# A change to a kernel

A Trainium2 kernel in raw Bass. Each change is traced through the code before it is run; then its result is given, and at the end why.

## The inputs

From the reference program:

~~~python
D_MODEL = 1024
BATCH = 1
SEQ = 1024
DEPTH = 1
DEC_BATCH = 8
DEC_SEQ = 8
PAST_LEN = 8192
PAGE_SIZE = 128
D_LRU = D_MODEL // 2
LRU_HEADS = 8
LRU_HD = D_LRU // LRU_HEADS
LRU_CONV = 4
LRU_C = 8.0
D_SC = D_MODEL // 4
SC_CONV = 3
MEM_HEADS = 4
MEM_HD = (D_MODEL // 4) // MEM_HEADS
D_MEM = MEM_HEADS * MEM_HD
N_MEM = 256
D_MIX = D_LRU + D_SC + D_MEM
D_IN = 2 * D_LRU + 3 * D_SC + D_MEM
PEER_HEADS = 8
N_KEYS = 128
N_EXPERTS = N_KEYS * N_KEYS
PEER_DK = 256
PEER_TOPK = 16
PEER_BLOCK = 128
LN_EPS = 1e-5
RMS_EPS = 1e-6
DEEPNORM_ALPHA = (2.0 * DEPTH) ** 0.25
DEEPNORM_BETA = (8.0 * DEPTH) ** -0.25
kernel_name = 'hymba_rglru_shortconv_peer_step'
~~~

The reference program's inputs, by name, type and shape:

~~~text
x_prompt: float32 [1, 1024, 1024]
x_sample: float32 [8, 8, 1024]
mem_prompt: float32 [1, 256, 1024]
cache_mem_k: float32 [1, 8, 256, 4, 64]
cache_mem_v: float32 [1, 8, 256, 4, 64]
state_lru_conv: float32 [1, 8, 3, 512]
state_lru_h: float32 [1, 8, 512]
state_sc_conv: float32 [1, 8, 2, 256]
w_in: float32 [1, 1024, 2048]
lru_conv_w: float32 [1, 4, 512]
lru_conv_b: float32 [1, 512]
w_rg_a: float32 [1, 8, 64, 64]
b_rg_a: float32 [1, 512]
w_rg_x: float32 [1, 8, 64, 64]
b_rg_x: float32 [1, 512]
lru_lambda: float32 [1, 512]
sc_conv_w: float32 [1, 3, 256]
w_mem_kv: float32 [1, 1024, 512]
g_lru: float32 [1, 512]
g_sc: float32 [1, 256]
g_mem: float32 [1, 256]
w_out: float32 [1, 1024, 1024]
ln1_g: float32 [1, 1024]
ln1_b: float32 [1, 1024]
peer_wq: float32 [1, 1024, 2048]
peer_keys: float32 [1, 8, 2, 128, 128]
peer_u: float32 [1, 16384, 1024]
peer_v: float32 [1, 16384, 1024]
ln2_g: float32 [1, 1024]
ln2_b: float32 [1, 1024]
~~~

## The kernel

This version passes the check below. Parts that the changes do not touch are left out, as marked.

~~~python
import numpy as np
import concourse.bass as bass
from concourse import mybir
F32 = mybir.dt.float32
U32 = mybir.dt.uint32
ALU = mybir.AluOpType
ACT = mybir.ActivationFunctionType
AX = mybir.AxisListType
P = 128
D = 1024
KD = D // P
SEQ, SB, SS = 1024, 8, 8
NS = SB * SS
NT = SEQ + NS
NTD = NT + NS
BLOCKS = [(0, 384), (384, 384), (768, 320)]
LASTP = SEQ - 768
D_LRU, D_SC, D_MEM = 512, 256, 256
CL, CS, CM = D_LRU // P, D_SC // P, D_MEM // P
HD, MH, NM = 64, 4, 256
MC = NM // P
LRU_CONV, SC_CONV = 4, 3
PH, DK, NK, TOPK = 8, 128, 128, 16
SIDES = 2 * PH
SLOTS = PH * TOPK
TILES = SEQ // P
GRP = TOPK
RING = 8
DIAGS = 4
ALPHA = 2.0 ** 0.25
LN_EPS, RMS_EPS = 1e-5, 1e-6
LRU_C = 8.0
LOW = -3.0e38
PARAMS = [("conv_w", LRU_CONV * CL), ("conv_b", CL), ("b_a", CL), ("b_x", CL), ("lam", CL),
          ("sc_w", SC_CONV * CS), ("g", CL + CS + CM), ("h0", CL * SB)]
PCOL, NPAR = {}, 0
# ... lines 37 to 39 left out
STATES = [("conv_p", CL * 3), ("h_p", CL), ("sc_p", CS * 2), ("conv_s", CL * SB * 3), ("h_s", CL * SB),
          ("sc_s", CS * SB * 2)]
SCOL, NST = {}, 0
# ... lines 43 to 46 left out
    def __init__(self, arena, at):
        self.arena, self.at = arena, at
    def take(self, cols):
        a = self.arena[:, self.at:self.at + cols]
        self.at += cols
        return a
class Chain:
    def __init__(self, eng, sem):
        self.eng, self.sem, self.n = eng, sem, 0
    def did(self, ins):
        ins.then_inc(self.sem, 1)
        self.n += 1
        return self.n
    def wait(self):
        self.eng.wait_ge(self.sem, self.n)
    def link(self, ins):
        self.did(ins)
        self.wait()
    def restart(self):
        self.eng.sem_clear(self.sem)
        self.n = 0
def build(nc, A, O):
    ctx = []
    def sem(name):
        s = nc.semaphore(name)
        ctx.append(s)
        return s.__enter__()
    def sb(name, shape, dt=F32):
        t = nc.sbuf_tensor(name, shape, dt)
        ctx.append(t)
        return t.__enter__()
    ARENA = 50432
    arena_t = sb("arena", [P, ARENA])
    arena = arena_t[:, :]
# ... lines 81 to 92 left out
    wkv = m.take(KD * 2 * D_MEM).rearrange("p (k n) -> p k n", k=KD)
    ring = [arena[:, w.at + i * 2 * D:w.at + (i + 1) * 2 * D] for i in range(RING)]
    b = Carver(arena, r.at)
    kvp = b.take(MC * 2 * D_MEM)
# ... lines 97 to 115 left out
    ln_v = ln.rearrange("p (i n) -> p i n", i=4)
    keysT = c.take(SIDES * NK)
    n = Carver(arena, c.at)
    xt = [n.take(D) for _ in range(2)]
    x1o = [n.take(D) for _ in range(2)]
    x1To = [n.take(D) for _ in range(2)]
    wst = [c.take(KD * DK) for _ in range(2)]
    x1c = c.take(D)
    x1n = c.take(D)
    x1Tn = c.take(D).rearrange("p (k t) -> p k t", k=KD)
    junk = [c.take(D) for _ in range(2)]
    diag = [c.take(P) for _ in range(DIAGS)]
    qTs = [c.take(P) for _ in range(2)]
    cand = [c.take(TOPK * TOPK) for _ in range(2)]
    onehot = c.take(TOPK * TOPK)
    sk1, sk2 = c.take(NK), c.take(NK)
    yout = c.take(D)
    x1T0 = yout.rearrange("p (k t) -> p k t", k=KD)
    assert max(x.at for x in (r, a, b, c, n)) <= ARENA, [x.at for x in (r, a, b, c, n)]
    consts = sb("consts", [P, 3 * P + TOPK])
    ident, fold, ones = (consts[:, i * P:(i + 1) * P] for i in range(3))
    iota16 = consts[:, 3 * P:3 * P + TOPK]
    par = sb("par", [P, NPAR])
    hb = sb("hb", [P, 8 * CL])
    st = sb("st", [P, NST])
    scst = sb("scst", [P, CS * SB * 2])
    cvst = sb("cvst", [P, CL * SB * 3])
    zero = sb("zero", [P, P])
    small = sb("small", [P, 64])
    eps = sb("eps", [P, 2])
    bst = sb("bst", [P, 12])
    mv = sb("mv", [P, 4])
    val = sb("val", [P, 2 * TOPK])
    idx = sb("idx", [P, 2 * TOPK], U32)
    idxf = sb("idxf", [P, 2 * TOPK])
    top = sb("top", [P, TOPK])
    ci = sb("ci", [P, TOPK], U32)
    ch = sb("ch", [P, 2 * TOPK], U32)
    ef = sb("ef", [P, 2 * TOPK])
    eu = sb("eu", [P, TOPK], U32)
    idx_w = sb("idx_w", [P, 2 * SLOTS], U32)
    sc_n = sb("sc_n", [P, SLOTS])
    ga_c = sb("ga_c", [P, SLOTS])
    ex = sb("ex", [P, SLOTS])
    den = sb("den", [P, 2 * PH])
    ibuf = [sb(f"ibuf{i}", [P, RING], U32) for i in range(2)]
    gbuf = sb("gbuf", [P, GRP])
    acts = sb("acts", [P, GRP])
    gel = sb("gel", [P, GRP])
    pt = nc.psum_tensor("ps", [P, 8 * 512], F32)
    ctx.append(pt)
    ps = pt.__enter__()
    bank = [ps[:, i * 512:(i + 1) * 512] for i in range(8)]
    ld = {k: sem("ld_" + k) for k in ("consts", "par", "cvst", "scst", "wrg", "memT", "wkv", "ln", "ckT", "cv",
                                      "wout", "wq", "keys", "x1T0", "x1T", "x1")}
    ld_xT = [sem(f"ld_xT{i}") for i in range(3)]
    ld_win = [sem(f"ld_win{i}") for i in range(4)]
    ld_xt = [sem(f"ld_xt{i}") for i in range(2)]
    st_kv, st_state, st_y = sem("st_kv"), sem("st_state"), sem("st_y")
    st_x1 = [sem(f"st_x1_{i}") for i in range(2)]
    st_x1T = [sem(f"st_x1T_{i}") for i in range(2)]
    proj_done, evac_done = sem("proj_done"), sem("evac_done")
    kv_done, kv_copied, kt_done, kt_copied = sem("kv_done"), sem("kv_copied"), sem("kt_done"), sem("kt_copied")
    conv_done, gate_mm, gate_ev, tau_done = sem("conv_done"), sem("gate_mm"), sem("gate_ev"), sem("tau_done")
    q_ready, root_done, y_done, sq_done = sem("q_ready"), sem("root_done"), sem("y_done"), sem("sq_done")
    rms_mm, rms_root, rms_done, prep_done, uexp_done = (sem("rms_mm"), sem("rms_root"), sem("rms_done"),
                                                        sem("prep_done"), sem("uexp_done"))
    s_mm, s_max, s_exp, s_norm, t_mm, t_copied, pv_mm, ym_done = (
        sem("s_mm"), sem("s_max"), sem("s_exp"), sem("s_norm"), sem("t_mm"), sem("t_copied"), sem("pv_mm"),
        sem("ym_done"))
    stt_mm, stt_cp, att_done = sem("stt_mm"), sem("stt_cp"), sem("att_done")
    op_mm, z_done, var_done, sd_done, x1_done, xt_mm, xt_cp = (
        sem("op_mm"), sem("z_done"), sem("var_done"), sem("sd_done"), sem("x1_done"), sem("xt_mm"), sem("xt_cp"))
    dve_c, turned, pe_zero = sem("dve_chain"), sem("turned"), sem("pe_zero")
    w_staged, w_used, qt_mm, qt_cp, sk_mm, sk_used = (sem("w_staged"), sem("w_used"), sem("qt_mm"), sem("qt_cp"),
                                                      sem("sk_mm"), sem("sk_used"))
    g_exp_in, g_exp, idx_ready = sem("g_exp_in"), sem("g_exp"), sem("idx_ready")
    gath = [sem(f"gath{i}") for i in range(RING)]
    dots, gelus, diags, used, y_mm, y_free, x1c_free, x1c_ready = (
        sem("dots"), sem("gelus"), sem("diags"), sem("used"), sem("y_mm"), sem("y_free"), sem("x1c_free"),
        sem("x1c_ready"))
    yo_ready, yo_free, v2_done, sd2_done = sem("yo_ready"), sem("yo_free"), sem("v2_done"), sem("sd2_done")
    def pcol(name, i):
        return par[:, PCOL[name] + i:PCOL[name] + i + 1]
    UNITS = [("lru", i, [i, CL + i]) for i in range(CL)] + \
            [("sc", i, [2 * CL + i, 2 * CL + CS + i, 2 * CL + 2 * CS + i]) for i in range(CS)] + \
            [("q", 0, [2 * CL + 3 * CS, 2 * CL + 3 * CS + 1])]
    MORDER = [mm for _, _, ms in UNITS for mm in ms]
    JOB0 = [3 * sum(len(x[2]) for x in UNITS[:k]) for k in range(len(UNITS) + 1)]
    NU = len(UNITS)
    AT = TILES + 1
    NL = TILES + 1
    def seg(buf, halo):
        return buf[:, 0:halo + SEQ], buf[:, halo + SEQ:].rearrange("p (s t) -> p s t", s=SB)
    xlp, xls = seg(xl, 3)
    cxp, cxs = seg(cx, 2)
    def tok(buf):
        return buf[:, 0:SEQ], buf[:, SEQ:NT].rearrange("p (s t) -> p s t", s=SB)
# ... lines 214 to 216 left out
    ONE, EARLY, LATE = (0, 4), (0, 2), (7, 2)
    STAGE, QUERY, COPY_Q, KEYS, TOP = 0, 1, 3, 4, 6
    TOP0_EXP = TOP
    TAIL = 12
    def due(routes, s, step):
        return [(r_, side) for r_ in routes for side in range(2) if r_[3][0] + side * r_[3][1] + step == s]
    def tile0_turn(h):
        return [(h * 2 + 2, 0, h + 2, EARLY), (h * 2 + 3, 1, h, LATE)]
    def next_turn(tile, h):
        return [(tile * PH + h, tile, h, ONE)]
    LEAD = 2
    def all_turns(eng, turn, begin, end):
        begin(0)
        with eng.Fori(0, PH - LEAD) as h:
            turn(h, 0, h, tile0_turn(h))
        with eng.Fori(PH - LEAD, PH) as h:
            turn(h, 0, h, next_turn(1, h))
        end(0)
        with eng.Fori(1, TILES) as tau:
            begin(tau)
            turn(tau * PH, tau, 0, next_turn(tau + 1, 0), True)
            with eng.Fori(1, PH) as h:
                turn(tau * PH + h, tau, h, next_turn(tau + 1, h))
            end(tau)
        begin(TILES)
        turn(TILES * PH, TILES, 0, [], True)
        with eng.Fori(1, PH // 2) as h:
            turn(h + TILES * PH, TILES, h, [])
        end(TILES)
    @block.sync
    def _(sp):
        def load(name, dst, src):
            sp.dma_start(dst, src).then_inc(ld[name] if isinstance(name, str) else name, 16)
        load("consts", consts[:, :], A["consts"])
        load("par", par[:, :], A["par"])
# ... lines 252 to 292 left out
        def x1T_of(row):
            return O["x1T"][bass.ds(row, P), :].rearrange("p (k t) -> p k t", k=KD)
# ... lines 295 to 299 left out
        load("x1", x1n, O["x1"][P:2 * P, :])
        sp.nop().then_inc(yo_free, 1)
        with sp.Fori(1, TILES) as tau:
            sp.wait_ge(qt_mm, (tau + 1) * SIDES + 2)
# ... lines 304 to 306 left out
            sp.wait_ge(yo_ready, tau)
            sp.dma_start(O["y"][bass.ds(tau * P - P, P), :], yout).then_inc(st_y, 16)
            sp.wait_ge(st_y, tau * 16)
            sp.nop().then_inc(yo_free, 1)
        for t in (TILES - 1, TILES):
            sp.wait_ge(yo_ready, t + 1)
            sp.dma_start(O["y"][t * P:(t + 1) * P, :], yout).then_inc(st_y, 16)
            sp.wait_ge(st_y, 16 * (t + 1))
            sp.nop().then_inc(yo_free, 1)
    @block.gpsimd
    def _(pool):
        def turn(turn_no, tile, h, routes, tail=False):
            first = turn_no * GRP
            for half in range(2):
                pool.wait_ge(idx_ready, 2 * turn_no + half + 1)
                pool.sem_inc(turned, 1)
                for i in range(RING):
                    s = half * RING + i
                    pool.wait_ge(used, first + s + 1)
                    pool.sem_inc(turned, 1)
                    pool.indirect_dma_start(
                        out=ring[i], out_offset=None, in_=A["uv"],
                        in_offset=bass.IndirectOffsetOnAxis(ap=ibuf[half][:, i:i + 1], axis=0)).then_inc(gath[i], 16)
        all_turns(pool, turn, lambda tile: None, lambda tile: None)
    def is_tile0(tile):
        return isinstance(tile, int) and tile == 0
    @block.tensor
    def _(pe):
# ... lines 335 to 363 left out
        def gates(c_):
            if c_ == 0:
                pe.wait_ge(ld["wrg"], 16)
            pe.wait_ge(conv_done, c_ + 1)
            for bi, (t0, tn) in enumerate(BLOCKS):
                for g in range(2):
                    job = (c_ * 3 + bi) * 2 + g
                    if job >= 2:
                        pe.wait_ge(gate_ev, job - 1)
                    mm(bank[3 + g][:, 0:tn], wrg_v[:, c_, g, :], xc[c_ % 2][:, t0:t0 + tn], start=True, stop=True)\
                        .then_inc(gate_mm, 1)
        def sumsq(k, first, last_, group):
            pe.wait_ge(sq_done, k + 1)
            if first and group:
                pe.wait_ge(rms_root, group)
            for bi, (t0, tn) in enumerate(BLOCKS):
                l_ = mm(bank[5 + bi][:, 0:tn], ones, sq[:, t0:t0 + tn], start=first, stop=last_)
            l_.then_inc(rms_mm, 1)
# ... lines 382 to 388 left out
        def transposes(t, heads):
            pe.wait_ge(s_norm, t + 1)
            if t >= 1:
                pe.wait_ge(t_copied, t)
            for j in range(heads * MC):
                last = nc.tensor.transpose(ps[:, 1024 + j * P:1024 + (j + 1) * P], prob[t % 2][:, j * P:(j + 1) * P],
                                           ident)
            last.then_inc(t_mm, 1)
        def scores(t):
            if t == 0:
                pe.wait_ge(evac_done, JOB0[NU])
            if t >= 1:
                pe.wait_ge(s_exp, t)
            for h in range(MH):
                lo = HD * (h % 2)
                j = (h % 2) * 2 + h // 2
                last = mm(ps[:, j * NM:(j + 1) * NM], qT[lo:lo + HD, h // 2, t * P:(t + 1) * P],
                          kT[lo:lo + HD, h // 2, :], start=True, stop=True)
            last.then_inc(s_mm, 1)
        def values(t):
            pe.wait_ge(t_copied, t + 1)
            if t >= 1:
                pe.wait_ge(ym_done, t)
            pv = probT[t % 2].rearrange("p (h c t) -> p h c t", h=MH, c=MC)
            for h in range(MH):
                lo = HD * (h % 2)
                for c_ in range(MC):
                    last = mm(bank[4][lo:lo + HD, (h // 2) * P:(h // 2) * P + P],
                              kv_v[:, c_, D_MEM + h * HD:D_MEM + (h + 1) * HD], pv[:, (h % 2) * 2 + h // 2, c_, :],
                              start=c_ == 0, stop=c_ == MC - 1)
            last.then_inc(pv_mm, 1)
# ... lines 420 to 461 left out
        def turn_x1(t):
            pe.wait_ge(x1_done, t + 1)
            if t >= 1:
                pe.wait_ge(xt_cp, t)
            for k in range(KD):
                last = nc.tensor.transpose(ps[:, 2048 + k * P:2048 + (k + 1) * P], x1o[t % 2][:, k * P:(k + 1) * P],
                                           ident)
            last.then_inc(xt_mm, 1)
        for t in range(NL):
# ... lines 471 to 474 left out
            for k in range(KD):
                for hf in range(2):
                    last = mm(bank[(t % 2) * 2 + hf], yT[:, k, t * P:(t + 1) * P],
                              w_out[:, k, hf * 512:(hf + 1) * 512], start=k == 0, stop=k == KD - 1)
            last.then_inc(op_mm, 1)
# ... lines 480 to 482 left out
        def query(route, side):
            R_, tile, h, _ = route
            src = x1Tn if not is_tile0(tile) else x1T0
            if side == 0:
                if is_tile0(tile):
                    pe.wait_ge(ld["x1T0"], 16)
                else:
                    pe.wait_ge(ld["x1T"], tile * 16)
            pe.wait_ge(w_staged, R_ * 2 + (side + 1))
            pe.wait_ge(qt_cp, R_ * 2 + (side + 1))
            for k in range(KD):
                last = mm(bank[2][:, 0:P], wst[side][:, k * P:(k + 1) * P], src[:, k, :], start=k == 0,
                          stop=k == KD - 1)
            last.then_inc(qt_mm, 1)
        def keyscore(route, side):
            R_, tile, h, _ = route
            pe.wait_ge(qt_cp, R_ * 2 + (side + 2))
            pe.wait_ge(sk_used, R_ * 2 + (side + 1))
            mm(bank[3][:, 0:NK], qTs[side], keysT[:, bass.ds(h * (2 * NK) + side * NK, NK)], start=True, stop=True)\
                .then_inc(sk_mm, 1)
        def turn(turn_no, tile, h, routes, tail=False):
            first = turn_no * GRP
            for s in range(GRP):
                pe.wait_ge(diags, first + s + 2)
                pe.wait_ge(gath[s % RING], turn_no * (16 * GRP // RING) + 16 * (s // RING + 1))
                v = ring[s % RING][:, D:2 * D]
                for hf in range(2):
                    last = mm(bank[hf], diag[s % DIAGS], v[:, hf * 512:(hf + 1) * 512], start=False, stop=False)
                last.then_inc(used, 1)
                for r_, side in due(routes, s, QUERY):
                    query(r_, side)
                for r_, side in due(routes, s, KEYS):
                    keyscore(r_, side)
        def open_y(tile):
            pe.wait_ge(y_free, tile + 1)
            for hf in range(2):
                mm(bank[hf], zero[:, :], ln[:, hf * 512:(hf + 1) * 512], start=True, stop=False)
        def close_y(tile):
            for hf in range(2):
                last = mm(bank[hf], zero[:, :], ln[:, hf * 512:(hf + 1) * 512], start=False, stop=True)
            last.then_inc(y_mm, 1)
        pe.wait_ge(pe_zero, 1)
        pe.wait_ge(ld["keys"], 16)
        pe.wait_ge(ld["ln"], 16)
        pe.nop().then_inc(qt_mm, 2)
        pe.nop().then_inc(sk_mm, 2)
        pe.nop().then_inc(used, RING)
        with pe.Fori(0, LEAD) as h:
            for side in range(2):
                query((h, 0, h, None), side)
                keyscore((h, 0, h, None), side)
        all_turns(pe, turn, open_y, close_y)
    @block.scalar
    def _(act):
        A_ = nc.scalar.activation
        act.wait_ge(prep_done, 1)
        A_(hb[:, CL:2 * CL], hb[:, 0:CL], ACT.Exp).then_inc(uexp_done, 1)
        def evac(k):
            kind, c_, ms = UNITS[k]
            job = JOB0[k]
            for j in range(len(ms)):
                for bi, (t0, tn) in enumerate(BLOCKS):
                    act.wait_ge(proj_done, job + 1)
                    src = bank[job % 3][:, 0:tn]
                    if bi == 0:
                        if kind == "lru" and j == 0 and k >= 1:
                            act.wait_ge(conv_done, k)
                        if kind == "lru" and j == 1 and k >= 2:
                            act.wait_ge(y_done, k - 1)
                        if kind == "sc" and j == 0:
                            act.wait_ge(y_done, k - 1 + c_)
                    if kind == "lru" and j == 0:
# ... lines 555 to 562 left out
                    else:
                        dst = qT[:, j, t0:t0 + tn]
                    A_(dst, src, ACT.Gelu if kind == "lru" and j else ACT.Copy).then_inc(evac_done, 1)
                    job += 1
        def square(k, src):
            if k >= 1:
                act.wait_ge(rms_mm, k)
            A_(sq, src, ACT.Square).then_inc(sq_done, 1)
        def post_gates(c_):
            if c_ >= 1:
                act.wait_ge(y_done, c_)
            for bi, (t0, tn) in enumerate(BLOCKS):
                for g, (dst, bias) in enumerate(((rb, "b_a"), (ib, "b_x"))):
                    act.wait_ge(gate_mm, (c_ * 3 + bi) * 2 + g + 1)
                    A_(dst[:, t0:t0 + tn], bank[3 + g][:, 0:tn], ACT.Sigmoid, bias=pcol(bias, c_)).then_inc(gate_ev, 1)
            act.wait_ge(gate_ev, (c_ + 1) * 6)
            if c_ == 0:
                act.wait_ge(prep_done, 2)
            A_(rb, rb, ACT.Tanh, scale=hb[:, 7 * CL + c_:7 * CL + c_ + 1]).then_inc(tau_done, 1)
            act.wait_ge(q_ready, c_ + 1)
            A_(qb, qb, ACT.Sqrt, scale=-1.0).then_inc(root_done, 1)
        def rms(group, width):
            done = (CL, CL + CS, CL + CS + CM)[group]
            act.wait_ge(rms_mm, done)
            for bi, (t0, tn) in enumerate(BLOCKS):
                last = A_(rmsb[:, t0:t0 + tn], bank[5 + bi][:, 0:tn], ACT.Sqrt, scale=1.0 / width, bias=eps[:, 0:1])
            last.then_inc(rms_root, 1)
        act.wait_ge(kt_done, CM)
        for e in range(CM):
            A_(kT[:, e, :], bank[2 + e][:, 0:NM], ACT.Copy).then_inc(kt_copied, 1)
        act.wait_ge(ld["par"], 16)
        for k in range(NU):
# ... lines 595 to 606 left out
        def attend(t, heads, base):
            act.wait_ge(s_max, t + 1)
            if t >= 2:
                act.wait_ge(t_mm, t - 1)
            for h in range(heads):
                last = A_(prob[t % 2][:, h * NM:(h + 1) * NM], ps[:, base + h * NM:base + (h + 1) * NM], ACT.Exp,
                          scale=HD ** -0.5, bias=small[:, (t % 2) * 16 + 4 + h:(t % 2) * 16 + 5 + h],
                          accum_out=small[:, (t % 2) * 16 + 8 + h:(t % 2) * 16 + 9 + h])
            last.then_inc(s_exp, 1)
        def copyT(t, heads):
            act.wait_ge(t_mm, t + 1)
            if t >= 2:
                act.wait_ge(pv_mm, t - 1)
            A_(probT[t % 2][:, 0:heads * NM], ps[:, 1024:1024 + heads * NM], ACT.Copy).then_inc(t_copied, 1)
        act.wait_ge(rms_done, 2)
        for t in range(TILES):
# ... lines 623 to 626 left out
        act.wait_ge(stt_mm, 1)
        A_(st_s.rearrange("p (g n) -> p g n", g=2), ps[:, 0:D].rearrange("p (g n) -> p g n", g=2)[:, :, 0:NM], ACT.Copy).then_inc(stt_cp, 1)
        attend(TILES, 2, 5 * 512)
        copyT(TILES, 2)
# ... lines 631 to 634 left out
        def dev(t):
            act.wait_ge(var_done, t + 1)
            A_(mv[:, 2:3], mv[:, 1:2], ACT.Sqrt, bias=eps[:, 1:2]).then_inc(sd_done, 1)
        def copy_x1T(t):
            act.wait_ge(xt_mm, t + 1)
            if t >= 2:
                act.wait_ge(st_x1T[t % 2], 16 * (t // 2))
            A_(x1To[t % 2], ps[:, 2048:2048 + D], ACT.Copy).then_inc(xt_cp, 1)
        for t in range(NL):
            dev(t)
            if t >= 1:
                copy_x1T(t - 1)
        copy_x1T(NL - 1)
        def stage(route, side):
            R_, _, h, _ = route
            act.wait_ge(qt_mm, R_ * 2 + (side + 1))
            A_(wst[side], wq[:, bass.ds(h * (2 * KD * DK) + side * (KD * DK), KD * DK)], ACT.Copy)\
                .then_inc(w_staged, 1)
        def copy_q(route, side):
            R_ = route[0]
            act.wait_ge(qt_mm, R_ * 2 + (side + 3))
            act.wait_ge(sk_mm, R_ * 2 + (side + 1))
            A_(qTs[side], bank[2][:, 0:P], ACT.Copy).then_inc(qt_cp, 1)
        act.wait_ge(ld["wq"], 16)
        act.wait_ge(ld["x1"], 16)
        act.nop().then_inc(qt_cp, 1)
        def softmax_exp(k, width=SLOTS):
            act.wait_ge(g_exp_in, k + 1)
            A_(ex[:, 0:width], ex[:, 0:width], ACT.Exp).then_inc(g_exp, 1)
        def next_x1(tile):
            act.wait_ge(ld["x1"], tile * 16 + 16)
            act.wait_ge(x1c_free, tile + 1)
            A_(x1c, x1n, ACT.Copy).then_inc(x1c_ready, 1)
        def dev2(tile):
            act.wait_ge(v2_done, tile + 1)
            A_(mv[:, 2:3], mv[:, 1:2], ACT.Sqrt, bias=eps[:, 1:2]).then_inc(sd2_done, 1)
        def turn(turn_no, tile, h, routes, tail=False):
            first = turn_no * GRP
            for s in range(GRP):
                act.wait_ge(dots, first + s + 1)
                if s == 0:
                    act.wait_ge(diags, first + 1)
                A_(gel[:, s:s + 1], acts[:, s:s + 1], ACT.Gelu).then_inc(gelus, 1)
                for r_, side in due(routes, s, STAGE):
                    stage(r_, side)
                for r_, side in due(routes, s, COPY_Q):
                    copy_q(r_, side)
                if tail and s == TAIL:
                    dev2(tile - 1)
                for r_, side in due(routes, s, TOP0_EXP):
                    if side == 1 and is_tile0(r_[1]):
                        softmax_exp(r_[2], TOPK)
        def end(tile):
            if is_tile0(tile):
                softmax_exp(PH)
            elif not (isinstance(tile, int) and tile == TILES):
                softmax_exp(tile + PH)
            if not (isinstance(tile, int) and tile == TILES):
                next_x1(tile + 1)
        next_x1(0)
        with act.Fori(0, LEAD) as h:
            for side in range(2):
                stage((h, 0, h, None), side)
                copy_q((h, 0, h, None), side)
            softmax_exp(h, TOPK)
        all_turns(act, turn, lambda tile: None, end)
        dev2(TILES)
    @block.vector
    def _(dve):
        V = nc.vector
        chain = Chain(dve, dve_c)
        link, did = chain.link, chain.did
        did(V.memset(eps[:, 0:1], RMS_EPS))
        did(V.memset(eps[:, 1:2], LN_EPS))
        V.memset(zero[:, :], 0.0).then_inc(pe_zero, 1)
        chain.wait()
        dve.wait_ge(ld["par"], 16)
        lam = par[:, PCOL["lam"]:PCOL["lam"] + CL]
        H = [hb[:, i * CL:(i + 1) * CL] for i in range(8)]
        V.scalar_tensor_tensor(H[0], lam, -1.0, lam, ALU.mult, ALU.min).then_inc(prep_done, 1)
        dve.wait_ge(uexp_done, 1)
        link(V.tensor_scalar(H[2], H[1], 2.0, None, ALU.add))
        link(V.reciprocal(H[3], H[2]))
        link(V.tensor_tensor(H[2], H[1], H[3], ALU.mult))
# ... lines 719 to 726 left out
        for c_ in range(MC):
            dve.wait_ge(kv_done, c_ + 1)
            V.tensor_copy(kv_v[:, c_, :], bank[c_]).then_inc(kv_copied, 1)
        dve.wait_ge(ld["cvst"], 16)
        dve.wait_ge(ld["scst"], 16)
        did(V.memset(xlp[:, 0:3], 0.0))
        chain.wait()
        def save(name, width, c_, src, n_):
            dst = st[:, SCOL[name] + c_ * width:SCOL[name] + (c_ + 1) * width]
            if n_:
                dst = dst.rearrange("p (s t) -> p s t", s=SB)
            return V.tensor_copy(dst, src)
        def taps(out_, buf, halo, w_name, c_, bias):
            for j in range(halo + 1):
                wj = pcol(w_name, c_ * (halo + 1) + j)
                for o_, b_, n_ in ((tok(out_)[0], seg(buf, halo)[0], SEQ), (tok(out_)[1], seg(buf, halo)[1], SS)):
# ... lines 743 to 748 left out
                    else:
                        last = did(V.scalar_tensor_tensor(o_, x_, wj, o_, ALU.mult, ALU.add))
                chain.wait()
        def conv(k):
            c_ = k
            did(V.tensor_copy(xls[:, :, 0:3], cvst[:, c_ * SB * 3:(c_ + 1) * SB * 3].rearrange("p (s t) -> p s t", s=SB)))
            chain.wait()
            dve.wait_ge(evac_done, JOB0[k] + 3)
            did(save("conv_p", 3, c_, xlp[:, SEQ:SEQ + 3], 0))
            did(save("conv_s", SB * 3, c_, xls[:, :, SS:SS + 3], 1))
            if k >= 2:
                dve.wait_ge(y_done, k - 1)
                dve.wait_ge(gate_mm, (k - 1) * 6)
            taps(xc[c_ % 2], xl, 3, "conv_w", c_, pcol("conv_b", c_))
            dve.nop().then_inc(conv_done, 1)
        def recur(c_):
            dve.wait_ge(tau_done, c_ + 1)
# ... lines 766 to 769 left out
            V.scalar_tensor_tensor(qb, db, 2.0, db, ALU.subtract, ALU.mult).then_inc(q_ready, 1)
            chain.wait()
            dve.wait_ge(gate_ev, (c_ + 1) * 6)
            link(V.tensor_tensor(ib, ib, xc[c_ % 2], ALU.mult))
# ... lines 774 to 780 left out
            did(V.memset(a0, 0.0))
            chain.wait()
            link(V.tensor_tensor_scan(db, ab, ib, 0.0, ALU.mult, ALU.add))
            did(save("h_p", 1, c_, db[:, SEQ - 1:SEQ], 0))
            did(V.tensor_copy(st[:, SCOL["h_s"] + c_ * SB:SCOL["h_s"] + (c_ + 1) * SB], tok(db)[1][:, :, SS - 1]))
            dve.wait_ge(evac_done, JOB0[c_] + 6)
            link(V.tensor_tensor(yT[:, c_, 0:NT], db, gg[c_ % 2], ALU.mult))
            dve.nop().then_inc(y_done, 1)
        def short_conv(k):
            c_ = UNITS[k][1]
# ... lines 791 to 795 left out
            did(V.tensor_tensor(cxs[:, :, 2:], tok(scc)[1], tok(scx)[1], ALU.mult))
            chain.wait()
            did(save("sc_p", 2, c_, cxp[:, SEQ:SEQ + 2], 0))
            did(save("sc_s", SB * 2, c_, cxs[:, :, SS:SS + 2], 1))
            taps(yT[:, CL + c_, 0:NT], cx, 2, "sc_w", c_, None)
            link(V.tensor_tensor(yT[:, CL + c_, 0:NT], yT[:, CL + c_, 0:NT], scb, ALU.mult))
            dve.nop().then_inc(y_done, 1)
        def norm(group, lo, hi):
            dve.wait_ge(rms_root, group + 1)
            link(V.reciprocal(rmsb, rmsb))
            for k in range(lo, hi):
                did(V.scalar_tensor_tensor(yT[:, k, 0:NT], yT[:, k, 0:NT], pcol("g", k), rmsb, ALU.mult, ALU.mult))
            chain.wait()
            dve.nop().then_inc(rms_done, 1)
        for k in range(NU):
            if k < CL:
# ... lines 812 to 819 left out
        def biases(t, heads, base):
            o = (t % 2) * 16
            dve.wait_ge(s_mm, t + 1)
            if t >= 2:
                dve.wait_ge(s_norm, t - 1)
            link(V.tensor_reduce(small[:, o:o + heads],
                                 ps[:, base:base + heads * NM].rearrange("p (h m) -> p h m", h=heads), AX.X, ALU.max))
            V.tensor_scalar(small[:, o + 4:o + 4 + heads], small[:, o:o + heads], -HD ** -0.5, None, ALU.mult)\
                .then_inc(s_max, 1)
        def normalize(t, heads):
            o = (t % 2) * 16
            dve.wait_ge(s_exp, t + 1)
            link(V.reciprocal(small[:, o + 12:o + 12 + heads], small[:, o + 8:o + 8 + heads]))
            for h in range(heads):
                pr = prob[t % 2][:, h * NM:(h + 1) * NM]
                did(V.tensor_scalar(pr, pr, small[:, o + 12 + h:o + 13 + h], None, ALU.mult))
            chain.wait()
            dve.nop().then_inc(s_norm, 1)
        def take_y(t):
            dve.wait_ge(pv_mm, t + 1)
            w_ = P if t < TILES else NS
            V.tensor_copy(yT[:, CL + CS:, t * P:t * P + w_],
                          bank[4][:, 0:CM * w_].rearrange("p (c t) -> p c t", c=CM)).then_inc(ym_done, 1)
        for t in range(TILES):
            biases(t, MH, 0)
# ... lines 845 to 852 left out
        link(V.tensor_copy(yT[:, :, NT:NTD], yT[:, :, SEQ:NT]))
        dve.nop().then_inc(rms_done, 1)
        dve.nop().then_inc(att_done, 1)
        def layernorm(x_, psum, z, dst, gi, var_sem, sd_sem, tile, zsem):
            ins = V.scalar_tensor_tensor(z, x_, ALPHA, psum, ALU.mult, ALU.add)
            link(ins)
            dve.nop().then_inc(zsem, 1)
            for hf in range(2):
                did(V.bn_stats(bst[:, hf * 6:(hf + 1) * 6], z[:, hf * 512:(hf + 1) * 512]))
            chain.wait()
            link(V.bn_aggr(mv[:, 0:2], bst[:, :]))
            dve.nop().then_inc(var_sem, 1)
            dve.wait_ge(sd_sem, tile + 1)
            link(V.reciprocal(mv[:, 3:4], mv[:, 2:3]))
            link(V.tensor_scalar(z, z, mv[:, 0:1], mv[:, 3:4], ALU.subtract, ALU.mult))
            link(V.tensor_tensor(z, z, ln_v[:, gi, :], ALU.mult))
            link(V.tensor_tensor(dst, z, ln_v[:, gi + 1, :], ALU.add))
        dve.wait_ge(ld["ln"], 16)
        for t in range(NL):
            dve.wait_ge(op_mm, t + 1)
            dve.wait_ge(ld_xt[t % 2], 16 * (t // 2 + 1))
            if t >= 2:
                dve.wait_ge(st_x1[t % 2], 16 * (t // 2))
                dve.wait_ge(xt_mm, t - 1)
            layernorm(xt[t % 2], ps[:, (t % 2) * D:(t % 2 + 1) * D], x1o[t % 2], x1o[t % 2], 0, var_done, sd_done, t,
                      z_done)
            dve.nop().then_inc(x1_done, 1)
        dve.wait_ge(ld["x1"], 16)
        for s_ in (sk_used, x1c_free, y_free, diags):
            dve.nop().then_inc(s_, 1)
        def top16(scr, src, vals, inds):
            link(V.max(vals[:, 0:8], src))
            did(V.max_index(inds[:, 0:8], vals[:, 0:8], src))
            link(V.match_replace(scr, vals[:, 0:8], src, LOW))
            link(V.max(vals[:, 8:16], scr))
            link(V.max_index(inds[:, 8:16], vals[:, 8:16], scr))
        def side_top(route, side):
            dve.wait_ge(sk_mm, route[0] * 2 + (side + 3))
            link(V.tensor_copy(sk1, bank[3][:, 0:NK]))
            dve.nop().then_inc(sk_used, 1)
            top16(sk2, sk1, val[:, side * TOPK:(side + 1) * TOPK], idx[:, side * TOPK:(side + 1) * TOPK])
        def b3(ap, inner):
            return (ap.unsqueeze(2) if inner else ap.unsqueeze(1)).broadcast_to([P, TOPK, TOPK])
        def head_top(route):
            v3 = cand[0].rearrange("p (i j) -> p i j", i=TOPK)
            oh = onehot.rearrange("p (i j) -> p i j", i=TOPK)
            did(V.tensor_copy(idxf[:, :], idx[:, :]))
            link(V.tensor_tensor(v3, b3(val[:, 0:TOPK], True), b3(val[:, TOPK:], False), ALU.add))
            top16(cand[1], cand[0], top, ci)
            did(V.tensor_scalar(ch[:, 0:TOPK], ci[:, :], 4, None, ALU.logical_shift_right))
            did(V.tensor_scalar(ch[:, TOPK:], ci[:, :], TOPK - 1, None, ALU.bitwise_and))
            chain.wait()
            for sd in range(2):
                link(V.tensor_tensor(oh, b3(ch[:, sd * TOPK:(sd + 1) * TOPK], True), b3(iota16, False), ALU.is_equal))
                link(V.tensor_tensor(oh, oh, b3(idxf[:, sd * TOPK:(sd + 1) * TOPK], False), ALU.mult))
                link(V.tensor_reduce(ef[:, sd * TOPK:(sd + 1) * TOPK], oh, AX.X, ALU.add))
            link(V.scalar_tensor_tensor(eu[:, :], ef[:, 0:TOPK], float(NK), ef[:, TOPK:], ALU.mult, ALU.add))
            if is_tile0(route[1]):
                tile0_gates(route[2])
                return
            for lo, hh in ((0, route[2]), (P // 2, (route[2] + PH // 2) % PH)):
                did(V.tensor_copy(idx_w[lo:lo + P // 2, bass.ds(hh * TOPK + SLOTS, TOPK)], eu[lo:lo + P // 2, :]))
                did(V.tensor_copy(sc_n[lo:lo + P // 2, bass.ds(hh * TOPK, TOPK)], top[lo:lo + P // 2, :]))
            chain.wait()
        def tile0_gates(h):
            did(V.tensor_copy(idx_w[:, bass.ds(h * TOPK, TOPK)], eu[:, :]))
            link(V.tensor_scalar(ex[:, 0:TOPK], top[:, :], top[:, 0:1], None, ALU.subtract))
            dve.nop().then_inc(g_exp_in, 1)
            dve.wait_ge(g_exp, h + 1)
            link(V.tensor_reduce(den[:, 0:1], ex[:, 0:TOPK], AX.X, ALU.add))
            link(V.reciprocal(den[:, 1:2], den[:, 0:1]))
            link(V.tensor_scalar(ga_c[:, bass.ds(h * TOPK, TOPK)], ex[:, 0:TOPK], den[:, 1:2], None, ALU.mult))
        def promote(tile):
            s3 = sc_n[:, :].rearrange("p (h k) -> p h k", h=PH)
            e3 = ex[:, :].rearrange("p (h k) -> p h k", h=PH)
            did(V.tensor_copy(idx_w[:, 0:SLOTS], idx_w[:, SLOTS:]))
            link(V.tensor_tensor(e3, s3, s3[:, :, 0:1].broadcast_to([P, PH, TOPK]), ALU.subtract))
            dve.nop().then_inc(g_exp_in, 1)
            dve.wait_ge(g_exp, tile + PH)
            link(V.tensor_reduce(den[:, 0:PH], e3, AX.X, ALU.add))
            link(V.reciprocal(den[:, PH:], den[:, 0:PH]))
            link(V.tensor_tensor(ga_c[:, :].rearrange("p (h k) -> p h k", h=PH), e3,
                                 den[:, PH:].unsqueeze(2).broadcast_to([P, PH, TOPK]), ALU.mult))
        def put_diag(first, s, sel):
            dve.wait_ge(gelus, first + s + 1)
            dve.wait_ge(used, first + s + 1 + RING - DIAGS)
            V.tensor_scalar(diag[s % DIAGS], sel, gel[:, s:s + 1], gbuf[:, s:s + 1], ALU.mult, ALU.mult)\
                .then_inc(diags, 1)
        def turn(turn_no, tile, h, routes, tail=False):
            first = turn_no * GRP
            sel = fold if isinstance(tile, int) and tile == TILES else ident
            chain.restart()
            dve.wait_ge(diags, first + 1)
            link(V.tensor_copy(gbuf[:, :], ga_c[:, bass.ds(h * GRP, GRP)]))
            dve.wait_ge(x1c_ready, tile + 1)
            for s in range(GRP):
                dve.wait_ge(gath[s % RING], turn_no * (16 * GRP // RING) + 16 * (s // RING + 1))
                V.tensor_tensor_reduce(out=junk[s % 2], in0=ring[s % RING][:, 0:D], in1=x1c, scale=1.0, scalar=0.0,
                                       op0=ALU.mult, op1=ALU.add, accum_out=acts[:, s:s + 1]).then_inc(dots, 1)
                if s >= 1:
                    put_diag(first, s - 1, sel)
                if s % RING == RING - 1:
                    V.tensor_copy(ibuf[s // RING][:, :], idx_w[:, bass.ds(h * GRP + (GRP + s + 1 - RING), RING)])\
                        .then_inc(idx_ready, 1)
                sides = due(routes, s, TOP)
                if s == GRP - 1:
                    put_diag(first, s, sel)
                    sides = [x for s_ in range(s, s + GRP) for x in due(routes, s_, TOP)]
                for r_, side in sides:
                    side_top(r_, side)
                    if side == 1:
                        head_top(r_)
                if tail and s == TAIL:
                    finish(tile - 1)
        def residual(tile):
            dve.wait_ge(y_mm, tile + 1)
            dve.wait_ge(yo_free, tile + 1)
            link(V.scalar_tensor_tensor(yout, x1c, ALPHA, ps[:, 0:D], ALU.mult, ALU.add))
            dve.nop().then_inc(y_free, 1)
            dve.nop().then_inc(x1c_free, 1)
        def finish(tile):
            for hf in range(2):
                did(V.bn_stats(bst[:, hf * 6:(hf + 1) * 6], yout[:, hf * 512:(hf + 1) * 512]))
            chain.wait()
            link(V.bn_aggr(mv[:, 0:2], bst[:, :]))
            dve.nop().then_inc(v2_done, 1)
            dve.wait_ge(sd2_done, tile + 1)
            link(V.reciprocal(mv[:, 3:4], mv[:, 2:3]))
            link(V.tensor_scalar(yout, yout, mv[:, 0:1], mv[:, 3:4], ALU.subtract, ALU.mult))
            link(V.tensor_tensor(yout, yout, ln_v[:, 2, :], ALU.mult))
            link(V.tensor_tensor(yout, yout, ln_v[:, 3, :], ALU.add))
            dve.nop().then_inc(yo_ready, 1)
        def end(tile):
            chain.restart()
            if not (isinstance(tile, int) and tile == TILES):
                promote(tile + 1)
            residual(tile)
        chain.wait()
        with dve.Fori(0, LEAD) as h:
            chain.restart()
            for side in range(2):
                side_top((h, 0, h, None), side)
            head_top((h, 0, h, None))
        chain.restart()
        for i in range(2):
            V.tensor_copy(ibuf[i][:, :], idx_w[:, i * RING:(i + 1) * RING]).then_inc(idx_ready, 1)
        all_turns(dve, turn, lambda tile: None, end)
        finish(TILES)
    for x in reversed(ctx):
        x.__exit__(None, None, None)
INPUTS = ["consts", "par", "cvst", "scst", "wrg", "memT", "wkv", "w_in", "xT", "w_out", "ln", "ckT", "cv", "x_tok",
          "wq", "keys", "uv"]
def kernel(**inp):
    import concourse.bacc as bacc
    from concourse.bass_utils import run_bass_kernel_spmd
    i = {k: np.asarray(v) for k, v in inp.items()}
    def cols(v, n):
        v = v.reshape(-1, n, P)
        return np.ascontiguousarray(v.transpose(2, 1, 0).reshape(P, -1))
    xs = i["x_sample"].reshape(NS, D)
    x_tok = np.concatenate([i["x_prompt"][0], xs, xs])
    xT = np.concatenate([i["x_prompt"][0], xs]).T
    def by_k(m):
        return np.ascontiguousarray(m.reshape(-1, P, m.shape[1]).transpose(1, 0, 2))
# ... lines 1017 to 1027 left out
    consts = np.concatenate([np.eye(P), half[:, None] == half[None, :], np.ones((P, P)),
                             np.tile(np.arange(TOPK), (P, 1))], axis=1).astype(np.float32)
# ... lines 1030 to 1032 left out
    wq = i["peer_wq"][0].reshape(KD, P, SIDES, DK).transpose(1, 2, 0, 3)
    keys = i["peer_keys"][0].reshape(SIDES, NK, DK).transpose(2, 0, 1)
    arrays = {
        "consts": consts, "par": par, "cvst": cols(i["state_lru_conv"][0], CL),
# ... lines 1037 to 1046 left out
    for name in INPUTS:
        arr = np.ascontiguousarray(arrays[name], dtype=np.float32)
        feeds["in_" + name] = arr
        A[name] = nc.dram_tensor("in_" + name, arr.shape, F32, kind="ExternalInput").ap()
    O = {}
    for name, shape in (("kv", (NM, 2 * D_MEM)), ("states", (P, NST)), ("y", ((TILES + 1) * P, D))):
        O[name] = nc.dram_tensor("out_" + name, shape, F32, kind="ExternalOutput").ap()
    for name in ("x1", "x1T"):
        O[name] = nc.dram_tensor("scratch_" + name, ((TILES + 1) * P, D), F32).ap()
# ... lines 1056 to 1058 left out
    def state(name, n, *rest):
        w = n * int(np.prod(rest, dtype=int))
        v = st[:, SCOL[name]:SCOL[name] + w].reshape(P, n, *rest)
        axes = list(range(2, 2 + len(rest))) + [1, 0]
        return np.ascontiguousarray(v.transpose(axes)).reshape(*rest, n * P)
# ... lines 1064 to 1069 left out
~~~

## The check

Each version is built for the chip and then run in the instruction-level simulator with its race detector on. The run must end, and the outputs must be finite and agree with the reference within bounds. A version can fail by a data race, a semaphore race, a deadlock, NaN or inf, wrong values, a read of memory that it has not written, or a refusal by the build. The simulator fills memory that was never written with NaN and refuses most reads of bytes that still belong to an earlier tile.

## Change 1, to the kernel above

~~~diff
--- before.py
+++ after.py
@@ -128,7 +128,7 @@
     qTs = [c.take(P) for _ in range(2)]
     cand = [c.take(TOPK * TOPK) for _ in range(2)]
     onehot = c.take(TOPK * TOPK)
-    sk1, sk2 = c.take(NK), c.take(NK)
+    sk2 = c.take(NK)
     yout = c.take(D)
     x1T0 = yout.rearrange("p (k t) -> p k t", k=KD)
     assert max(x.at for x in (r, a, b, c, n)) <= ARENA, [x.at for x in (r, a, b, c, n)]
@@ -162,6 +162,7 @@
     gbuf = sb("gbuf", [P, GRP])
     acts = sb("acts", [P, GRP])
     gel = sb("gel", [P, GRP])
+    wt = sb("wt", [P, GRP])
     pt = nc.psum_tensor("ps", [P, 8 * 512], F32)
     ctx.append(pt)
     ps = pt.__enter__()
@@ -186,11 +187,12 @@
     stt_mm, stt_cp, att_done = sem("stt_mm"), sem("stt_cp"), sem("att_done")
     op_mm, z_done, var_done, sd_done, x1_done, xt_mm, xt_cp = (
         sem("op_mm"), sem("z_done"), sem("var_done"), sem("sd_done"), sem("x1_done"), sem("xt_mm"), sem("xt_cp"))
-    dve_c, turned, pe_zero = sem("dve_chain"), sem("turned"), sem("pe_zero")
+    dve_c, turned, dve_turned, pe_zero = sem("dve_chain"), sem("turned"), sem("dve_turned"), sem("pe_zero")
     w_staged, w_used, qt_mm, qt_cp, sk_mm, sk_used = (sem("w_staged"), sem("w_used"), sem("qt_mm"), sem("qt_cp"),
                                                       sem("sk_mm"), sem("sk_used"))
     g_exp_in, g_exp, idx_ready = sem("g_exp_in"), sem("g_exp"), sem("idx_ready")
     gath = [sem(f"gath{i}") for i in range(RING)]
+    gates_in, weights = sem("gates_in"), sem("weights")
     dots, gelus, diags, used, y_mm, y_free, x1c_free, x1c_ready = (
         sem("dots"), sem("gelus"), sem("diags"), sem("used"), sem("y_mm"), sem("y_free"), sem("x1c_free"),
         sem("x1c_ready"))
@@ -503,7 +505,7 @@
         def turn(turn_no, tile, h, routes, tail=False):
             first = turn_no * GRP
             for s in range(GRP):
-                pe.wait_ge(diags, first + s + 2)
+                pe.wait_ge(diags, first + s + 1)
                 pe.wait_ge(gath[s % RING], turn_no * (16 * GRP // RING) + 16 * (s // RING + 1))
                 v = ring[s % RING][:, D:2 * D]
                 for hf in range(2):
@@ -658,6 +660,7 @@
         act.wait_ge(ld["wq"], 16)
         act.wait_ge(ld["x1"], 16)
         act.nop().then_inc(qt_cp, 1)
+        act.nop().then_inc(gelus, GRP)
         def softmax_exp(k, width=SLOTS):
             act.wait_ge(g_exp_in, k + 1)
             A_(ex[:, 0:width], ex[:, 0:width], ACT.Exp).then_inc(g_exp, 1)
@@ -670,11 +673,18 @@
             A_(mv[:, 2:3], mv[:, 1:2], ACT.Sqrt, bias=eps[:, 1:2]).then_inc(sd2_done, 1)
         def turn(turn_no, tile, h, routes, tail=False):
             first = turn_no * GRP
+            sel = fold if isinstance(tile, int) and tile == TILES else ident
             for s in range(GRP):
-                act.wait_ge(dots, first + s + 1)
+                act.wait_ge(dots, first + s + 3)
+                A_(gel[:, s:s + 1], acts[:, s:s + 1], ACT.Gelu).then_inc(gelus, 1)
                 if s == 0:
-                    act.wait_ge(diags, first + 1)
-                A_(gel[:, s:s + 1], acts[:, s:s + 1], ACT.Gelu).then_inc(gelus, 1)
+                    A_(gbuf[:, :], ga_c[:, bass.ds(h * GRP, GRP)], ACT.Copy).then_inc(gates_in, 1)
+                    act.wait_ge(gates_in, turn_no + 1)
+                act.wait_ge(gelus, first + (s + 1 + GRP))
+                A_(wt[:, s:s + 1], gel[:, s:s + 1], ACT.Copy, scale=gbuf[:, s:s + 1]).then_inc(weights, 1)
+                act.wait_ge(weights, first + s + 1)
+                act.wait_ge(used, first + s + 1 + RING - DIAGS)
+                A_(diag[s % DIAGS], sel, ACT.Copy, scale=wt[:, s:s + 1]).then_inc(diags, 1)
                 for r_, side in due(routes, s, STAGE):
                     stage(r_, side)
                 for r_, side in due(routes, s, COPY_Q):
@@ -878,19 +888,22 @@
                       z_done)
             dve.nop().then_inc(x1_done, 1)
         dve.wait_ge(ld["x1"], 16)
-        for s_ in (sk_used, x1c_free, y_free, diags):
+        for s_ in (sk_used, x1c_free, y_free):
             dve.nop().then_inc(s_, 1)
-        def top16(scr, src, vals, inds):
+        dve.nop().then_inc(dots, len(junk))
+        def top16(scr, src, vals, inds, src_read=None):
             link(V.max(vals[:, 0:8], src))
             did(V.max_index(inds[:, 0:8], vals[:, 0:8], src))
             link(V.match_replace(scr, vals[:, 0:8], src, LOW))
+            if src_read is not None:
+                dve.nop().then_inc(src_read, 1)
             link(V.max(vals[:, 8:16], scr))
             link(V.max_index(inds[:, 8:16], vals[:, 8:16], scr))
         def side_top(route, side):
             dve.wait_ge(sk_mm, route[0] * 2 + (side + 3))
-            link(V.tensor_copy(sk1, bank[3][:, 0:NK]))
-            dve.nop().then_inc(sk_used, 1)
-            top16(sk2, sk1, val[:, side * TOPK:(side + 1) * TOPK], idx[:, side * TOPK:(side + 1) * TOPK])
+            dve.sem_inc(dve_turned, 1)
+            top16(sk2, bank[3][:, 0:NK], val[:, side * TOPK:(side + 1) * TOPK], idx[:, side * TOPK:(side + 1) * TOPK],
+                  sk_used)
         def b3(ap, inner):
             return (ap.unsqueeze(2) if inner else ap.unsqueeze(1)).broadcast_to([P, TOPK, TOPK])
         def head_top(route):
@@ -933,30 +946,22 @@
             link(V.reciprocal(den[:, PH:], den[:, 0:PH]))
             link(V.tensor_tensor(ga_c[:, :].rearrange("p (h k) -> p h k", h=PH), e3,
                                  den[:, PH:].unsqueeze(2).broadcast_to([P, PH, TOPK]), ALU.mult))
-        def put_diag(first, s, sel):
-            dve.wait_ge(gelus, first + s + 1)
-            dve.wait_ge(used, first + s + 1 + RING - DIAGS)
-            V.tensor_scalar(diag[s % DIAGS], sel, gel[:, s:s + 1], gbuf[:, s:s + 1], ALU.mult, ALU.mult)\
-                .then_inc(diags, 1)
         def turn(turn_no, tile, h, routes, tail=False):
             first = turn_no * GRP
-            sel = fold if isinstance(tile, int) and tile == TILES else ident
             chain.restart()
-            dve.wait_ge(diags, first + 1)
-            link(V.tensor_copy(gbuf[:, :], ga_c[:, bass.ds(h * GRP, GRP)]))
             dve.wait_ge(x1c_ready, tile + 1)
             for s in range(GRP):
+                if s % RING == 0:
+                    dve.wait_ge(gelus, first + (s + RING))
+                dve.wait_ge(dots, first + s + 1)
                 dve.wait_ge(gath[s % RING], turn_no * (16 * GRP // RING) + 16 * (s // RING + 1))
                 V.tensor_tensor_reduce(out=junk[s % 2], in0=ring[s % RING][:, 0:D], in1=x1c, scale=1.0, scalar=0.0,
                                        op0=ALU.mult, op1=ALU.add, accum_out=acts[:, s:s + 1]).then_inc(dots, 1)
-                if s >= 1:
-                    put_diag(first, s - 1, sel)
                 if s % RING == RING - 1:
                     V.tensor_copy(ibuf[s // RING][:, :], idx_w[:, bass.ds(h * GRP + (GRP + s + 1 - RING), RING)])\
                         .then_inc(idx_ready, 1)
                 sides = due(routes, s, TOP)
                 if s == GRP - 1:
-                    put_diag(first, s, sel)
                     sides = [x for s_ in range(s, s + GRP) for x in due(routes, s_, TOP)]
                 for r_, side in sides:
                     side_top(r_, side)
@@ -988,14 +993,14 @@
                 promote(tile + 1)
             residual(tile)
         chain.wait()
-        with dve.Fori(0, LEAD) as h:
+        for h in range(LEAD):
             chain.restart()
             for side in range(2):
                 side_top((h, 0, h, None), side)
             head_top((h, 0, h, None))
-        chain.restart()
-        for i in range(2):
-            V.tensor_copy(ibuf[i][:, :], idx_w[:, i * RING:(i + 1) * RING]).then_inc(idx_ready, 1)
+            if h == 0:
+                for i in range(2):
+                    V.tensor_copy(ibuf[i][:, :], idx_w[:, i * RING:(i + 1) * RING]).then_inc(idx_ready, 1)
         all_turns(dve, turn, lambda tile: None, end)
         finish(TILES)
     for x in reversed(ctx):
~~~

### Trace

1. The hunks in order.
 - `sk1` leaves carver `c`, so `yout` and `x1T0` start 128 columns lower.
 - `wt` [P,16] is added.
 - Semaphores `dve_turned`, `gates_in` and `weights` are added.
 - PE waits `diags` at `first + s + 1` instead of `+ 2`.
 - ACT gives `gelus` 16 at the start.
 - ACT `turn` now builds `gbuf`, `wt` and `diag`.
 - DVE's start value for `diags` goes, and `dots` starts at 2.
 - `top16` reads bank 3 directly and raises `sk_used` after `match_replace`.
 - `put_diag` goes; DVE waits on `gelus` and `dots` come in.
 - The LEAD loop becomes a Python loop, with the first `ibuf` copies after head 0.

2. Space. The arena stays 50432*4 = 201728 bytes. The printed small tensors add about 7824 bytes, making 209552; `wt` adds 64, making 209616. Against about 208 KiB, about 3,200 bytes remain. Lines 81 to 92 are left out, but the growth is only 64 bytes. The semaphores come to roughly 104, against the 256 on the core, of which some are reserved.

3. Does the lower `yout` meet a live buffer? From `wst` on, `c` takes 2048+1024+1024+1024+2048 = 7168 columns up to the end of `junk`, then 512+256+512+256+128 = 1664, so `yout` starts at 8832. Carver `n` starts at the same point and takes 6*1024 = 6144, so it ends below. The 128 columns were previously DVE scratch. The load of `x1T0` and part of the earlier layout are left out; nothing printed shows an overlap.

4. `dots` on DVE. `nop().then_inc(dots, 2)` gives 2. Element n waits for n+1: n=0 wants 1, n=1 wants 2, n=2 wants 3, so dot 0 has completed before `junk[0]` is rewritten. For n=16 the wait is 17, so 15 dots (0 to 14) are done. ACT waits n+3, so dot n itself is complete before `acts[:, s]` is read. All increments come from DVE in order, so no other increment can meet the wait.

5. Can DVE overwrite `acts` before ACT has read it? At s=0 and s=8 it waits `gelus >= first + s + 8`, with a start of 16. In turn 0 the values are 8 and 16, met by the start. In turn 1, s=0 wants 24: 8 Gelus done, elements 0 to 7, exactly the columns rewritten by s=0..7. s=8 wants 32: elements 8 to 15. A later turn with first=160 wants 168 and so 152 done, elements up to 151, whose columns are 0..7 of the preceding turn. Exact at both halves.

6. ACT's own chain. Gelu n is followed by `wait_ge(gelus, n + 17)`, so `gel` has landed. `gbuf` at s=0 is followed by `wait_ge(gates_in, turn_no + 1)`. `wt` is followed by `wait_ge(weights, n + 1)` before `diag` takes it as `scale`. The rewrite of `gbuf` in the next turn comes after all 16 `weights` waits. Rewriting `wt[:, s]` needs diag n-16 finished. Before that, the wait for n-1 demanded `used >= n + 4`, less 8 gives PE elements up to n-5, each having waited on its own diag. The read is closed.

7. Diag slots. ACT waits `used >= n + 5`, start 8, so n-3 PE elements are done, the last being n-4, the former user of slot n%4. PE waits `diags >= n + 1`, now with no start increment: n=0 wants the first diag. The `+ 2` and the start value left together.

8. `ga_c` now has a reader on another engine. RAW: DVE writes it in `promote` or `tile0_gates`, each ending in `link`, before the turn's first dot; ACT reads after `dots >= first + 3`. WAR: `promote(tile + 1)` writes `ga_c` only after `wait_ge(g_exp, tile + PH)` with its own argument, raised by `softmax_exp` in ACT's `end`, behind the last `gates_in` wait. For tile 1 the wait is 9: eight head exps plus `softmax_exp(PH)`. In tile 0, turn h reads head h while head h+2 is written; the columns differ.

9. Operands. `A_(diag, sel, ACT.Copy, scale=wt[...])` is out = func(scale*in) with a [P,1] pointer, which the Trainium skill's ScalarE page allows as scale. That the page gives Copy its own operand handling leaves a small doubt about the builder; nothing there forbids a pointer scale. ident*gelu*gate equals the old product. For tile 8 `sel` is still `fold`.

10. `V.max`, `max_index` and `match_replace` now take bank 3. The Trainium skill's PSUM page lets VectorE read PSUM, limits it to one PSUM tensor input, and exempts the match pairs; `vals` is in SBUF anyway. The `link` on `match_replace` waits for the full chain count, `max_index` included, so `sk_used` rises after all three reads. PE's next keyscore j waits `sk_used >= j + 1`, start 1: j side tops done. Thus no bank 3 collision. The removed copy's `link` guarded no other buffer: `val` and `idx` were last read under links in `head_top`.

11. Deadlock by hand, tile 0 EARLY. ACT copies q side 0 at s=3 and needs PE's query at s=1, which needs diag 1: issued. DVE's top of side 1 at s=8 needs PE's keyscore at s=6, which needs diag 6 and q copied at ACT s=5. ACT's exp at s=8 needs dot 8, issued before the top, and `used` up to element 4, which PE reaches with `sk_used` from the preceding tops. LATE: DVE s=13 needs PE s=11 and ACT s=10; s=15 needs PE s=13 and ACT s=12. All ahead.

12. ONE: DVE s=10 needs PE s=8, diag 8, ACT s=8, dot 8. PE s=8 wants `sk_used` from DVE s=6. The tail: `finish` at DVE s=12 needs ACT `dev2` at s=12, which needs dot 12 and PE element 8: reachable. DVE s=8 wants Gelu first-1, which ACT issues in the previous turn. No cycle.

13. With `put_diag` gone, are DVE's last dots done when x1c and the ring are handed over? `residual` waits `y_mm`; PE's close follows the last diag, which followed `dots`. A ring slot is refilled only after `used` for n-8, ordered after dot n-8 the same way.

14. The prologue. Head 0 ends in `link`, so `idx_w[:, 0:16]` is written before the `ibuf` copies. Head 1 writes columns 16 to 31. `idx_ready` still receives 2. Pool now gathers during head 1, still held by `used` of 8, raised after the out-projection. The `restart` between heads follows satisfied waits, and the removed one is replaced by `turn`'s. An integer h also works in `bass.ds`, as with h=0 in `all_turns`. `dve_turned` has no waiter.

15. No fault found on the printed lines. The riskiest new access is ACT's read of `ga_c` against `promote`, closed by DVE's `wait_ge(g_exp, tile + PH)`; next is the `acts` rewrite, closed by the half-turn `gelus` wait. The remaining doubt is the builder's view of the pointer scale on Copy and the unseen layout. The forecast is a pass.

Verdict before the run: it passes the check (chance of passing: 84 in 100).

### Result

The version passed the check.

## Why change 1 passed

A near version failed with a data race:

~~~text
RaceCondition: Single-core race (core 0)
WRITE(arena) without proper synchronization with prior op WRITE(arena) which is DVE instruction #373, but this WRITE is only synchronized with DVE instructions through #372.
Prior Instruction I-5536 : DVE TENSOR_TENSOR_REDUCE wait:S[gath0]>=R[DVE_tmp_5533] out=[dt.float32@arena_set+45056:[[50432, 128], [1, 1024]], dt.float32@acts_set:[[16, 128], [1, 1]]] in=[dt.float32@arena_set+16384:[[50432, 128], [1, 1024]], dt.float32@arena_set+41984:[[50432, 128], [1, 1024]], 0, 1] isa_opcode=174 verify=True op_name=TENSOR_TENSOR_REDUCE rd1_en=True subdim=0 shape=CustomDveShape.TTSS imm2=0.0 row=1 perf_max=0 stateful=False 
[cut]
~~~

From that version to this one:

~~~diff
--- before.py
+++ after.py
@@ -676,5 +676,5 @@
             sel = fold if isinstance(tile, int) and tile == TILES else ident
             for s in range(GRP):
-                act.wait_ge(dots, first + s + 1)
+                act.wait_ge(dots, first + s + 3)
                 A_(gel[:, s:s + 1], acts[:, s:s + 1], ACT.Gelu).then_inc(gelus, 1)
                 if s == 0:
@@ -891,4 +891,5 @@
         for s_ in (sk_used, x1c_free, y_free):
             dve.nop().then_inc(s_, 1)
+        dve.nop().then_inc(dots, len(junk))
         def top16(scr, src, vals, inds, src_read=None):
             link(V.max(vals[:, 0:8], src))
@@ -953,4 +954,5 @@
                 if s % RING == 0:
                     dve.wait_ge(gelus, first + (s + RING))
+                dve.wait_ge(dots, first + s + 1)
                 dve.wait_ge(gath[s % RING], turn_no * (16 * GRP // RING) + 16 * (s // RING + 1))
                 V.tensor_tensor_reduce(out=junk[s % 2], in0=ring[s % RING][:, 0:D], in1=x1c, scale=1.0, scalar=0.0,
~~~

The easiest place to break is the scratch output of the dot product. Each dot writes `junk[s % 2]`, so dots n and n-2 write the same bytes.

In the passing kernel, `put_diag(first, s - 1, sel)` sat between dots and made DVE wait on `gelus`. ACT raised that only after waiting for dot s-1. The change moves this work to ACT. The remaining `gelus` wait comes at s=0 and s=8 and reaches back only to element n-9.

`dve.wait_ge(dots, first + s + 1)`, with `dots` starting at `len(junk)` = 2, restores the order: element n goes only after n-1 real dots, the last being n-2. ACT's `first + s + 3` absorbs the 2, so `acts[:, s]` is still complete before Gelu reads it.

The near version lacks these three edits. Its message names a write-write pair on `arena`. The prior op is a TENSOR_TENSOR_REDUCE at +45056, which is `x1c` (41984) plus 3072, that is `junk[0]`. It waits on `gath0`, so s is 0 or 8. The later op is cut; likely it is the dot two elements on.

The rule, from the message, is that DVE's queue order does not order two writes. The Trainium skill's VectorE page likewise denies that DRAIN makes a same-engine read-after-write safe, but states nothing for write-after-write. Nothing printed reads `junk`; harm on a chip is not run.

The trace in hindsight. The forecast was right. Step 4 decided it: it gives the `dots` counts (n=2 wants 3, n=16 wants 17 with dots 0 to 14 done) and ties them to rewriting `junk`. Step 5's half-turn counts for `acts` also recount (24, 32, 168). Step 15 ranked `ga_c` and `acts` as the riskiest accesses; the near run shows `junk` was the one that broke. The pass settles, for the build and the simulator, step 9's doubt about a pointer scale on Copy and step 10's bank 3 operands. Steps 2 and 3 rested partly on the left-out layout, which the pass bears out.

To carry over. When work that made an engine wait between its own instructions moves to another engine, list each scratch buffer those waits also ordered, and recount the new wait against the number of slots, including any start value and every other waiter on that semaphore.
